# A change to a kernel

A Trainium2 kernel in raw Bass. Each change is traced through the code before it is run; then its result is given, and at the end why.

## The inputs

From the reference program:

~~~python
D_MODEL = 2048
BATCH = 1
SEQ = 256
DEPTH = 1
MEM_LEN = 256
EPS = 1e-6
SG_CHUNK = 128
SG_GROUPS = 8
SG_WIDTH = D_MODEL // 2
SG_GROUP_DIM = SG_WIDTH // SG_GROUPS
GLA_HEADS = 4
GLA_DK = D_MODEL // 2
GLA_DV = D_MODEL
GLA_HEAD_K = GLA_DK // GLA_HEADS
GLA_HEAD_V = GLA_DV // GLA_HEADS
GLA_GATE_RANK = 16
GLA_TAU = 16.0
GLA_CHUNK = 64
GLA_LOG_DECAY_MIN = -1.0
XA_HEADS = 4
XA_HEAD_DIM = 128
XA_WIDTH = XA_HEADS * XA_HEAD_DIM
D_FF = 5632
CONV_WIDTH = 3
IN_SPLITS = (2 * SG_WIDTH, GLA_DK, GLA_DK, GLA_DV, GLA_DV, GLA_GATE_RANK, D_MODEL, D_MODEL)
N_IN = 2 * SG_WIDTH + 2 * GLA_DK + 2 * GLA_DV + GLA_GATE_RANK + 2 * D_MODEL
CHUNK = 64
D_MIX = D_MODEL
ATTN_WIDTH = D_MIX // 2
SSD_WIDTH = D_MIX - ATTN_WIDTH
ATTN_HEAD_DIM = 128
ATTN_Q_HEADS = ATTN_WIDTH // ATTN_HEAD_DIM
ATTN_KV_HEADS = 2
ROPE_THETA = 500000.0
ROPE_PARTIAL_DIV = 4
IDX_HEADS = 16
IDX_HEAD_DIM = 64
IDX_TOPK_MAX = 256
Q_BLOCK = 128
SSD_HEAD_DIM = 64
SSD_HEADS = SSD_WIDTH // SSD_HEAD_DIM
def setup_inputs(seed=0):
    out = dict(first_inputs(seed))
    for name, value in second_inputs(seed + 1).items():
        if name != "x":
            out[name + "_2"] = value
    return out
def setup_inputs(seed=0):
    import zlib
    import numpy as np
    out = dict(_drawn_inputs(seed))
    spreads = {}
    factors = {'conv_b_2': 8.0, 'd_skip_2': 8.0, 'ssd_norm_w_2': 3.147, 'ln_b_2': 5.571, 'sg_ln_b': 2.875}
    for name, (base, spread) in spreads.items():
        noise = np.random.default_rng([zlib.crc32(name.encode()), seed]).standard_normal(out[name].shape)
        drawn = base * np.exp(spread * noise) if base else spread * noise
        out[name] = __import__('jax').numpy.asarray(drawn.astype(out[name].dtype))
    for name, factor in factors.items():
        out[name] = (out[name] * factor).astype(out[name].dtype)
    return out
~~~

## The kernel

This version passes the check below. Parts that the changes do not touch are left out, as marked.

~~~python
import math
import numpy as np
import concourse.bass as bass
from concourse import mybir
F = mybir.dt.float32
R = mybir.dt.float32r
ALU = mybir.AluOpType
ACT = mybir.ActivationFunctionType
AX = mybir.AxisListType
SEQ = 256
D = 2048
KC = D // 128
FF = 5632
EPS = 1e-6
# ... lines 15 to 22 left out
def shape_constants():
# ... lines 24 to 31 left out
    for rot, cc, cs in ((32, C_CA, C_SA), (16, C_CI, C_SI)):
        half = rot // 2
# ... lines 34 to 39 left out
def build(nc, I, cst_d, out_d):
# ... lines 41 to 61 left out
    def tt(out, a, b, op, *w):
        return put("dve", lambda e: e.tensor_tensor(out, a, b, op), w)
    def ts(out, a, s1, op0, s2, op1, *w):
        if op1 is None:
            return put("dve", lambda e: e.tensor_scalar(out, a, s1, None, op0), w)
        return put("dve", lambda e: e.tensor_scalar(out, a, s1, s2, op0, op1), w)
    def stt(out, a, s, b, op0, op1, *w):
        return put("dve", lambda e: e.scalar_tensor_tensor(out=out, in0=a, scalar=s, in1=b, op0=op0, op1=op1), w)
# ... lines 70 to 73 left out
    def recip(out, a, *w):
        return put("dve", lambda e: e.reciprocal(out, a), w)
    def reduce(out, a, op, *w):
        return put("dve", lambda e: e.tensor_reduce(out, a, AX.X, op), w)
    def act(out, a, func, *w, bias=0.0, scale=1.0, accum=None):
        if accum is None:
            return put("act", lambda e: e.activation(out, a, func, bias=bias, scale=scale), w)
        return put("act", lambda e: e.activation(out, a, func, bias=bias, scale=scale, accum_out=accum), w)
# ... lines 82 to 105 left out
    xth = at(XT, [128, KC, 256], R)
    xtl = at(XT + 16, [128, KC, 256], R)
    cst = at(K0, [128, C_END])
    ident = cst[:, C_ID:C_ID + 128]
# ... lines 110 to 114 left out
    VT = at(K0 + 4, [128, 6 * 128])
# ... lines 116 to 118 left out
    dg = at(K0 + 9.25, [128, 256])
# ... lines 120 to 130 left out
    def small(n):
        used[0] += n
        assert used[0] <= 256
        return st[:, used[0] - n:used[0]]
# ... lines 135 to 147 left out
    def group(name, w, kcs, cols, kind, xh, xl, ready, evac, chunk=4, k_off=0):
        groups.append(dict(name=name, w=w, kcs=kcs, cols=cols, kind=kind, xh=xh, xl=xl, ready=ready,
                           evac=evac, chunk=chunk, k_off=k_off))
    T = {}
    hooks = {}
    def hook(name, unit, fn):
        hooks.setdefault((name, unit), []).append(fn)
    def run():
        units = []
        for gi, g in enumerate(groups):
            k = 0
            ui = 0
            while k < g["kcs"]:
                nk = min(g["chunk"], g["kcs"] - k)
                units.append((gi, ui, k, nk))
# ... lines 163 to 167 left out
        landed, hi, lo, done = {}, {}, {}, {}
        set_free = [[], []]
        def dma(n):
# ... lines 171 to 177 left out
            k0 = g["k_off"] + k
            for c0, c in g["cols"]:
                src = g["w"][k0 * 128:(k0 + nk) * 128, c0:c0 + c].rearrange("(k p) c -> p k c", p=128)
# ... lines 181 to 196 left out
        def products(n):
# ... lines 198 to 202 left out
            h3 = wh[s][:, 0:nk * nc_].rearrange("p (k c) -> p k c", c=nc_)
# ... lines 204 to 211 left out
            for b, kk in order:
# ... lines 213 to 215 left out
                    if g["kind"] == "tok":
                        xs_ = slice(b * 128, b * 128 + 128)
                        trio = [(g["xh"][:, kg, xs_], h3[:, kk, :]), (g["xh"][:, kg, xs_], l3[:, kk, :]),
                                (g["xl"][:, kg, xs_], h3[:, kk, :])]
                        for q, (l, r) in enumerate(trio):
                            tok = mm(pset[b][:, 0:nc_], l, r, kg == 0 and q == 0, kg == g["kcs"] - 1 and q == 2, w,
                                     sig=final and q == 2)
                            w = []
                    else:
                        for f in range(2):
                            cs = slice((2 * b + f) * 128, (2 * b + f + 1) * 128)
                            o = pset[b][:, f * 256:(f + 1) * 256]
                            trio = [(h3[:, kk, cs], g["xh"][:, kg, :]), (h3[:, kk, cs], g["xl"][:, kg, :]),
                                    (l3[:, kk, cs], g["xh"][:, kg, :])]
                            for q, (l, r) in enumerate(trio):
                                tok = mm(o, l, r, kg == 0 and q == 0 and f == 0, kg == g["kcs"] - 1 and q == 2, w,
                                         sig=final and f == 1 and q == 2, share=True)
                                w = []
                    if final:
                        toks.append(tok)
            done[n] = tok
            T["pe:" + g["name"]] = tok
# ... lines 238 to 242 left out
        for n in range(min(2, n_units)):
# ... lines 244 to 247 left out
            for fn in hooks.pop(("first", n), []):
                fn()
        for n in range(n_units):
            gi, ui, k, nk = units[n]
            for fn in hooks.pop((groups[gi]["name"], "first" if ui == 0 else None), []):
# ... lines 253 to 263 left out
    def rstd_of(ssq, n, eps, *w):
        k = ssq.shape[-1]
        a, b = small(k), small(k)
        t = ts(a, ssq, 1.0 / n, ALU.mult, eps, ALU.add, *w)
        t = act(b, a, ACT.Sqrt, t)
        c = small(k)
        t = recip(c, b, t)
        return c, t
    def to_features(src, gcol, dst_h, dst_l, ready, kcs, src_ok, dst_ok, k0=0, scaled=None, early=False):
        turned = {}
        def turn_chunks(k2, tbs):
# ... lines 275 to 277 left out
            for j in range(2):
                for tb in tbs:
# ... lines 280 to 282 left out
                    if scaled is None:
                        t = tr(o, i_, fr, src_ok(k2 + j, tb), sig=sig)
                    else:
                        t = mm(o, i_, dg[:, 128 * tb:128 * tb + 128], True, True, fr, src_ok(k2 + j, tb), scaled[tb],
                               sig=sig)
                        T["dgpe"] = t if sig else T.get("dgpe")
# ... lines 289 to 291 left out
        if early:
            for tb in range(2):
                for k2 in range(k0, kcs, 2):
                    turn_chunks(k2, [tb])
        for k2 in range(k0, kcs, 2):
            if not early:
                turn_chunks(k2, [0, 1])
            (bi, b, fr), last = turned[k2]
            if gcol is None:
# ... lines 301 to 303 left out
            else:
                t0 = act(dst_h[:, k2, :], b[:, 0:256], ACT.Copy, last, dst_ok, scale=gcol(k2))
                t1 = act(dst_h[:, k2 + 1, :], b[:, 256:512], ACT.Copy, scale=gcol(k2 + 1))
                l0 = stt(dst_l[:, k2, :], b[:, 0:256], gcol(k2), dst_h[:, k2, :].bitcast(F), ALU.mult, ALU.subtract,
                         t1, dst_ok)
                tl = stt(dst_l[:, k2 + 1, :], b[:, 256:512], gcol(k2 + 1), dst_h[:, k2 + 1, :].bitcast(F), ALU.mult,
# ... lines 310 to 313 left out
    def half_sums(x, tb, hf, junk, ssq, ok, junk_ok):
        j = 2 * tb + hf
        c = slice(1024 * hf, 1024 * hf + 1024)
        return square(junk[:, c], x[:, tb, c], ssq[:, j:j + 1], ok, junk_ok)
    def prenorm_diag(ssq, tb, t):
        s1 = small(1)
        t1 = tt(s1, ssq[:, 2 * tb:2 * tb + 1], ssq[:, 2 * tb + 1:2 * tb + 2], ALU.add, t)
        r, t1 = rstd_of(s1, D, EPS, t1)
        return ts(dg[:, 128 * tb:128 * tb + 128], ident, r, ALU.mult, None, None, t1, T.get("dgpe"), t_id)
    def prenorm_sums(x, junk, ok, junk_ok):
        ssq = small(4)
        t = [half_sums(x, tb, hf, junk, ssq, ok[tb][hf], junk_ok) for tb in range(2) for hf in range(2)]
        T["junkB"] = t
        return ssq, t
    def prenorm_scale(ssq, t):
        return [prenorm_diag(ssq, tb, t[2 * tb:2 * tb + 2]) for tb in range(2)]
    def turn(x, gcol, key, ok, dst_ok, scaled, dst_h=None, dst_l=None, k0=0, k1=KC, early=False):
# ... lines 331 to 337 stand in the diff
            for tb in range(2):
                o = y[:, tb, c]
                if part is None:
                    t = T["dn0"] = vcopy(o, p[tb], done[tb], y_ok())
                    free.append(t)
                    ready.append(t)
                    continue
                acc = part[:, tb * 4 + i:tb * 4 + i + 1]
                if add:
# ... lines 347 to 357 stand in the diff
        return evac
    def postnorm(y, part, x, tag, x_ok):
        ssq = small(2)
        t = reduce(ssq, v3(part, 4), ALU.add, T[tag])
        r, t = rstd_of(ssq, D, EPS, t)
# ... lines 363 to 368 stand in the diff
    t_id = load("act", ident, cst_d[:, 0:128])
    t_pn = load("act", vraw[0:16, 0:128], I["pre_norm_mix"][0].rearrange("(r p) -> r p", p=128))
    act(small(1), ident[:, 0:1], ACT.Sqrt, t_id)
    t_ones = vset(ones, 1.0)
    x_ap = at(DD, [128, 2, D])
    x_src = I["x"][0].rearrange("(b p) d -> p b d", p=128)
    t_x = [[load("sp", x_ap[:, tb, 1024 * hf:1024 * hf + 1024], x_src[:, tb, 1024 * hf:1024 * hf + 1024])
            for hf in range(2)] for tb in range(2)]
    tv = {}
    def vec_rows(e, tile, r0, src, n):
        t = load(e, vraw[r0:r0 + n, tile * 128:(tile + 1) * 128], src.rearrange("(r p) -> r p", p=128))
        tv.setdefault(tile, []).append(t)
    vec_rows("pool", 0, 16, I["gla_b_gate"][0], 8)
    vec_rows("pool", 0, 24, I["gla_norm_g"][0], 4)
# ... lines 383 to 398 left out
    junk0 = at(M, [128, D])
    def first_vectors():
        bi, b, fr = bank()
        tl = put("pe", lambda e, b=b: e.transpose(b[:, 0:16], vraw[0:16, 0:128], ident[0:16, 0:16]), [t_pn, t_id])
# ... lines 403 to 405 left out
    ssq0, t0 = prenorm_sums(x_ap, junk0, t_x, None)
    th0 = prenorm_scale(ssq0, t0)
    def turn_vectors():
        bi, b, fr = bank()
        tl = put("pe", lambda e, b=b: e.transpose(b[:, 0:100], vraw[0:100, 0:128], ident[0:100, 0:100]), [fr, tv[0], t_pn])
# ... lines 411 to 413 left out
        for i in range(4):
            tl = put("pe", lambda e, b=b, i=i: e.transpose(b[:, 128 * i:128 * i + 88],
                                                           vraw[0:88, 128 * (i + 1):128 * (i + 2)], ident[0:88, 0:88]),
# ... lines 417 to 420 left out
        tl = put("pe", lambda e, b=b: e.transpose(b[:, 0:64], vraw[0:64, 640:768], ident[0:64, 0:64]),
# ... lines 422 to 427 left out
    hook("first", 0, lambda: turn(x_ap, gcols(0), "h1", t_x, T["vt0"], th0, k1=8))
    hook("vs0", 1, lambda: turn(x_ap, gcols(0), "h1", t_x, T["vt0"], th0, k0=8))
# ... lines 430 to 444 left out
        def f(p, done):
            r = [act(vs[:, tb, i * 512:(i + 1) * 512], p[tb], ACT.Gelu, done[tb]) for tb in range(2)]
            T["vs%d" % i] = r
            return r
        return f
    def evac_u(i):
        def f(p, done):
            r = [act(uT[:, 4 * i + 2 * b_:4 * i + 2 * b_ + 2, :], v3(p[b_], 256), ACT.Gelu, done[b_]) for b_ in range(2)]
            T["u%d" % i] = r
            return r
        return f
    for i in range(2):
        group("vs%d" % i, w_in, KC, [(1024 + 512 * i, 512)], "tok", xth, xtl, h1, evac_vs(i))
    for i in range(2):
        group("u%d" % i, w_in, KC, [(512 * i, 512)], "feat", xth, xtl, h1, evac_u(i))
# ... lines 460 to 475 left out
    def sg_norm(tb):
        def f():
            tt_ = []
            for i in range(2):
                o = stats[:, tb, 6 * i:6 * i + 6]
                a_ = vs[:, tb, i * 512:(i + 1) * 512]
                tt_.append(put("dve", lambda e, o=o, a_=a_: e.bn_stats(o, a_), [T["vs0"], T["vs1"]]))
            mv = small(2)
            s3 = stats[:, tb, :]
            t = put("dve", lambda e, mv=mv, s3=s3: e.bn_aggr(mv, s3), [tt_])
            r, t2 = rstd_of(mv[:, 1:2], 1.0, EPS, t)
            t3 = ts(vs[:, tb, :], vs[:, tb, :], mv[:, 0:1], ALU.subtract, r, ALU.mult, t2)
            t4 = tt(vs[:, tb, :], vs[:, tb, :], lng, ALU.mult, t3, T["lng"])
            T["vsn%d" % tb] = tt(vs[:, tb, :], vs[:, tb, :], lnb, ALU.add, t4, T["lnb"])
# ... lines 490 to 514 left out
    sig_a = at(M, [128, KC, 256])
    def evac_sig(dst, i, tag, ok):
        def f(p, done):
            r = [act(dst[:, 4 * i + 2 * b_:4 * i + 2 * b_ + 2, :], v3(p[b_], 256), ACT.Sigmoid, done[b_], ok())
                 for b_ in range(2)]
            T[tag + str(i)] = r
            return r
        return f
    for i in range(4):
        group("ma%d" % i, w_in, KC, [(8208 + 512 * i, 512)], "feat", xth, xtl, h1,
              evac_sig(sig_a, i, "sa", lambda: None))
    def evac_pa(i):
        def f(p, done):
            r = []
            for b_ in range(2):
                o = sig_a[:, 4 * i + 2 * b_:4 * i + 2 * b_ + 2, :]
                r.append(tt(o, v3(p[b_], 256), o, ALU.mult, done[b_], T["sa%d" % i]))
            T["ma_%d" % i] = r
            return r
        return f
    for i in range(4):
        group("pa%d" % i, I["w_proj_a"][0], 8, [(512 * i, 512)], "feat", yaTh, yaTl, reader("yaT"), evac_pa(i))
# ... lines 537 to 542 left out
    v_t = at(DD, [128, 2, D])
    og = at(G, [128, 2, D])
    AT = at(A + 8, [128, 4, 512])
    o_t = at(C, [128, 2, D])
    ybTh = at(A, [128, KC, 256], R)
    ybTl = at(G, [128, KC, 256], R)
# ... lines 549 to 554 left out
    group("glr", w_in, KC, [(8192, 128)], "tok", xth, xtl, h1, evac_glr, chunk=16)
    def gate1():
        bi, b, fr = bank()
        for tb in range(2):
# ... lines 559 to 562 left out
    def gate2():
        T["y"] = []
        for d2 in range(0, 8, 2):
# ... lines 566 to 570 left out
            for j in range(2):
                t = ts(bT[:, d2 + j, :], b[:, 256 * j:256 * j + 256], VT[:, 16 + d2 + j:17 + d2 + j], ALU.add, None,
                       None, tl, T["pe:ma1"], T["vt"])
            T["y"].append(t)
# ... lines 575 to 582 left out
    def gate_la():
        t = stt(bT2, bT2, 0.0, tmpG, ALU.min, ALU.subtract, T["log"])
        T["la"] = ts(bT2, bT2, 1.0 / 16.0, ALU.mult, -1.0, ALU.max, t)
    hook("q1", 0, gate_la)
    def gate_scan():
        tb_ = []
        for d in range(8):
            o, i_ = tmpG[:, d * 256:(d + 1) * 256], bT[:, d, :]
            tb_.append(put("dve", lambda e, o=o, i_=i_: e.tensor_tensor_scan(o, scan1, i_, 0.0, ALU.mult, ALU.add),
# ... lines 592 to 594 left out
    def gate_spans():
# ... lines 596 to 598 left out
        for i in range(4):
            own = ts(E[:, :, EO[i] + 64 * i:EO[i] + 64 * i + 64], b3[:, :, 64 * i:64 * i + 64], -1.0, ALU.mult, None, None,
                     tb_, T["pe:pa3"])
            if i:
                last = b3[:, :, 64 * i - 1:64 * i]
                prev = tt(E[:, :, EO[i]:EO[i] + 64 * i], E[:, :, EO[i - 1]:EO[i - 1] + 64 * i],
                          bc(last, [128, 8, 64 * i]), ALU.add, prev)
# ... lines 606 to 617 left out
        def f(p, done):
            r = [vcopy(qT[:, 4 * i + 2 * b_:4 * i + 2 * b_ + 2, :], v3(p[b_], 256), done[b_], T["pe:pa3"])
                 for b_ in range(2)]
            T["q%d" % i] = r
            return r
        return f
    def evac_k(i):
        def f(p, done):
            r = [vcopy(kT[:, 4 * i + 2 * b_:4 * i + 2 * b_ + 2, :], v3(p[b_], 256), done[b_]) for b_ in range(2)]
            T["k%d" % i] = r
            return r
# ... lines 629 to 637 left out
    def gate_k(part):
        def f():
            T.setdefault("ks", []).extend(
                tt(E[:, :, EO[i]:EO[i] + 64 * (i + 1)], E[:, :, EO[i]:EO[i] + 64 * (i + 1)],
                   kT[:, :, 0:64 * (i + 1)], ALU.mult, T["E"], T["k0"], T["k1"]) for i in part)
            if 3 in part:
                z = AT.rearrange("p h (a b) -> p (h a) b", b=256)[64:128, :, 0:64]
                T["ATz"] = vset(z, 0.0, T["ks"])
# ... lines 646 to 648 left out
    def gla_scores(hs):
        def f():
            for h in hs:
# ... lines 652 to 665 left out
                t2 = tt(av[:, :, 64:128], bv[:, :, 64:128], bc(triu[:, 64:128].unsqueeze(1), [128, 2, 64]), ALU.mult)
                t3 = vcopy(AT[:, h, 128:256], b[:, 128:256])
                mfree[bi] = [t3]
                T["AT%d" % h] = [t1, t2, t3]
# ... lines 670 to 673 left out
        def f(p, done):
            r = [vcopy(v_t[:, tb, 512 * i:512 * i + 512], p[tb], done[tb], T["yaT"][6]) for tb in range(2)]
            T["v%d" % i] = r
            return r
        return f
    for i in range(4):
        group("v%d" % i, w_in, KC, [(4096 + 512 * i, 512)], "tok", xth, xtl, h1, evac_v(i))
    ossq = small(8)
    def gla_out(h):
        def f():
            for cb in range(2):
# ... lines 685 to 698 left out
                T["o%d%d" % (cb, h)] = square(junk_o, o, ossq[:, j:j + 1], t, T["junk_ok"])
# ... lines 700 to 702 left out
    def set_junk():
        T["junk_ok"] = T["qs"]
# ... lines 705 to 708 left out
        def f(p, done):
            r = [act(og[:, tb, 512 * i:512 * i + 512], p[tb], ACT.Silu, done[tb], T["b"], T["E"], T["eb"], T["y"]) for tb in range(2)]
            T["og%d" % i] = r
            return r
        return f
    for i in range(4):
        group("og%d" % i, w_in, KC, [(6144 + 512 * i, 512)], "tok", xth, xtl, h1, evac_og(i))
    def gla_rstd():
        T["or"], T["orok"] = rstd_of(ossq, 512, EPS, [T["o%d%d" % (c, h)] for c in range(2) for h in range(4)])
    hook("og1", 0, gla_rstd)
    def gla_gate(h):
        def f():
            for cb in range(2):
                j = cb * 4 + h
                o = o_t[:, cb, 512 * h:512 * h + 512]
                T["yb%d%d" % (cb, h)] = stt(o, o, T["or"][:, j:j + 1], og[:, cb, 512 * h:512 * h + 512], ALU.mult,
                                            ALU.mult, T["orok"], T["og%d" % h])
# ... lines 726 to 730 left out
    def gla_turn(k0):
        def f():
            to_features(o_t, lambda k: VT[:, 24 + k % 4:25 + k % 4], ybTh, ybTl, T.setdefault("ybT", {}), k0 + 4,
                        lambda k, tb: T["yb%d%d" % (tb, k // 4)],
                        [T["yb%d3" % cb] for cb in range(2)] + [T["go3"]], k0)
# ... lines 736 to 738 left out
    sig_b = at(DD, [128, KC, 256])
    for i in range(4):
        group("mb%d" % i, w_in, KC, [(10256 + 512 * i, 512)], "feat", xth, xtl, h1,
# ... lines 742 to 744 left out
    def evac_pb(i):
        def f(p, done):
            r = []
            for b_ in range(2):
                c = slice(4 * i + 2 * b_, 4 * i + 2 * b_ + 2)
                m_ = v3(mt[b_], 256)
                t = tt(m_, v3(p[b_], 256), sig_b[:, c, :], ALU.mult, done[b_], T["sb%d" % i], T.get("mt%d" % b_), T["qs"])
                r.append(t)
                t = tt(m_, m_, sig_a[:, c, :], ALU.add, t, T["ma_%d" % i])
                th = act(xth[:, c, :], m_, ACT.Copy, t, T["pe:mb3"])
                tl_ = tt(xtl[:, c, :], m_, xth[:, c, :].bitcast(F), ALU.subtract, th, T["pe:mb3"])
                T["mt%d" % b_] = tl_
                T["mg"][4 * i + 2 * b_] = T["mg"][4 * i + 2 * b_ + 1] = [th, tl_]
            return r
        return f
    for i in range(4):
        group("pb%d" % i, I["w_proj_b"][0], KC, [(512 * i, 512)], "feat", ybTh, ybTl, reader("ybT"), evac_pb(i))
    xx = at(C, [128, 2, D])
    memTh = at(M, [128, KC, 256], R)
    memTl = at(DD, [128, KC, 256], R)
    junkB = at(B, [128, D])
# ... lines 766 to 768 left out
    def mem_load():
        s = I["mem"][0].rearrange("(b p) d -> p b d", p=128)
        ok = [T["pe:pb0"], T["ybT"][15]]
        T["mem"] = [[t, t] for t in [load("pool", xx[:, tb, :], s[:, tb, :], *ok) for tb in range(2)]]
    hook("pb1", 0, mem_load)
    def mem_sums():
        T["gb1"] = load("pool", gb, on_all(I["post_norm_mix"][0]), T["pe:pb3"])
        T["mems"] = prenorm_sums(xx, junkB, T["mem"], [T["mt0"], T["mt1"]])
    def mem_scale():
        T["memh"] = prenorm_scale(*T["mems"])
    hook("wo0", 0, mem_sums)
    hook("wo0", 2, mem_scale)
    def mem_turn(k0):
        def f():
            turn(xx, gcols(44), "memT", T["mem"], [T["mt0"], T["mt1"]], T["memh"], memTh, memTl, k0, k0 + 4)
            if k0 == 12:
                s = I["x"][0].rearrange("(b p) d -> p b d", p=128)
                T["x"] = [load("pool", xx[:, tb, :], s[:, tb, :], T["memT"][15]) for tb in range(2)]
# ... lines 787 to 789 left out
    gb = at(G, [128, D])
    yA = at(A, [128, 2, D])
    part1 = small(8)
    for i in range(4):
        group("wo%d" % i, I["w_out"][0], KC, [(512 * i, 512)], "tok", xth, xtl, reader("mg"),
              tok_store(yA, i, lambda: T["pe:pb3"], part1, "sq1", gb, lambda: T["gb1"], junk=junk_wo,
                        junk_ok=lambda: T["junkB"]))
# ... lines 797 to 800 left out
    pxT = at(B, [128, 8, 256])
    oxh = at(A + 12, [128, 4, 256], R)
    oxl = at(C + 16, [128, 4, 256], R)
    def norm1a():
        T["x1"] = postnorm(yA, part1, xx, "sq1", T["x"])
        T["x1s"] = prenorm_sums(xx, junkB, T["x1"], T["sq1"])
    def norm1b():
        T["x1h"] = prenorm_scale(*T["x1s"])
# ... lines 809 to 820 left out
    group("xk", I["xa_wk"][0], KC, [(0, 512)], "feat", memTh, memTl, reader("memT"), evac_kx)
    hook("xk", 0, norm1a)
    hook("xk", 1, norm1b)
    hook("xk", 3, lambda: turn(xx, gcols(28), "h2", T["x1"], T["pe:wo3"], T["x1h"], k1=8))
    hook("xq", 0, lambda: turn(xx, gcols(28), "h2", T["x1"], T["pe:wo3"], T["x1h"], k0=8))
    group("xq", I["xa_wq"][0], KC, [(0, 512)], "feat", xth, xtl, reader("h2"), evac_qx)
    group("xv", I["xa_wv"][0], KC, [(0, 512)], "tok", memTh, memTl, reader("memT"), evac_vx)
    XS = 128.0 ** -0.5
    mxx, nmx, sx, rx = small(8), small(8), small(8), small(8)
    def xa_scores():
        tx = []
        for h in range(4):
# ... lines 833 to 837 left out
            t = reduce(mxx[:, 2 * h:2 * h + 2], v3(b, 256), ALU.max, tl)
            t = ts(nmx[:, 2 * h:2 * h + 2], mxx[:, 2 * h:2 * h + 2], -XS, ALU.mult, None, None, t)
            for tb in range(2):
                j = 2 * h + tb
                t2 = act(px[:, j, :], b[:, 256 * tb:256 * tb + 256], ACT.Exp, t, T["h2"][15], bias=nmx[:, j:j + 1],
                         scale=XS, accum=sx[:, j:j + 1])
            mfree[bi] = [t2]
            tx.append(t2)
        t = recip(rx, sx, tx)
        T["px"] = tt(px, px, bc(rx.unsqueeze(2), [128, 8, 256]), ALU.mult, t)
    hook("xv", 1, xa_scores)
    def xa_turn():
        T["pxT"] = []
        for h in range(4):
# ... lines 852 to 857 left out
            t = vcopy(pxT[:, 2 * h:2 * h + 2, :], v3(b, 256), tl, T["h2"][15])
            mfree[bi] = [t]
            T["pxT"].append(t)
    hook("xv", 3, xa_turn)
    T["oxT"] = {}
    def xa_out():
        for h2 in range(0, 4, 2):
            bi, b, fr = bank()
            for j in range(2):
                for mc in range(2):
                    tl = mm(b[:, 256 * j:256 * j + 256], vx[:, mc, (h2 + j) * 128:(h2 + j + 1) * 128],
                            pxT[:, 2 * (h2 + j) + mc, :], mc == 0, mc == 1, fr, T["pxT"], T["vx"],
                            sig=(j == 1 and mc == 1))
                    fr = []
            th = act(oxh[:, h2:h2 + 2, :], v3(b, 256), ACT.Copy, tl)
            tl_ = tt(oxl[:, h2:h2 + 2, :], v3(b, 256), oxh[:, h2:h2 + 2, :].bitcast(F), ALU.subtract, th)
            mfree[bi] = [tl_]
            T["oxT"][h2] = T["oxT"][h2 + 1] = [th, tl_]
    hook("xo0", 0, xa_out)
    yM = at(M, [128, 2, D])
    part2 = small(8)
# ... lines 879 to 885 stand in the diff
    HF = FF // 256
    ach = at(G, [128, HF, 256], R)
    acl = at(G + 22, [128, HF, 256], R)
    cvt = [at(B + 4 * s, [128, 1024]) for s in range(2)]
# ... lines 890 to 898 stand in the diff
    yA2 = at(A, [128, 2, D])
    T["acT"] = {}
    ngr = [0]
    def evac_up(half, i):
        def f(p, done):
            s = ngr[0] % 2
            ngr[0] += 1
            c = cv[s]
            cols = [half * HF + 2 * i, half * HF + 2 * i + 1, 44 + half * HF + 2 * i, 44 + half * HF + 2 * i + 1]
            ok = [T.get("cv%d" % s), T["h3"][15], T["vt2"]]
            r = []
            for b_ in range(2):
                for j in range(2):
                    q = 2 * b_ + j
                    t = act(c[q], p[b_][:, 256 * j:256 * j + 256], ACT.Identity, done[b_], ok,
                            bias=VT[:, 128 + cols[q]:129 + cols[q]], scale=VT[:, 512 + cols[q]:513 + cols[q]])
                for j in range(2):
                    q = 2 * b_ + j
                    t1 = stt(c[q][:, 1:256], p[b_][:, 256 * j:256 * j + 255], VT[:, 384 + cols[q]:385 + cols[q]],
                             c[q][:, 1:256], ALU.mult, ALU.add, t)
                    t2 = stt(c[q][:, 2:256], p[b_][:, 256 * j:256 * j + 254], VT[:, 256 + cols[q]:257 + cols[q]],
                             c[q][:, 2:256], ALU.mult, ALU.add, t1)
                r.append(t2)
# ... lines 922 to 925 left out
            k = slice(2 * i, 2 * i + 2)
            wok = [T["pe:xo3"], T["x2"]] if half == 0 else [T["pe:dn03"]]
            th = act(ach[:, k, :], v3(cu, 256), ACT.Copy, t, wok)
            tl_ = tt(acl[:, k, :], v3(cu, 256), ach[:, k, :].bitcast(F), ALU.subtract, th, wok)
            T["cv%d" % s] = tl_
            T["acT"][(half, 2 * i)] = T["acT"][(half, 2 * i + 1)] = [th, tl_]
            return r
        return f
    part3 = small(8)
    gb3 = at(B, [128, D])
    for half in range(2):
        for i in range(HF // 2):
            c0 = half * HF * 128 + 256 * i
            group("up%d_%d" % (half, i), I["ffn_w_up"][0], KC, [(c0, 256), (FF + c0, 256)], "feat", xth, xtl,
                  reader("h3"), evac_up(half, i))
        for i in range(4):
# ... lines 942 to 948 stand in the diff
    def load_sqrt():
        act(small(1), ones[:, 0:1], ACT.Sqrt, t_ones)
    hook("xo1", 0, load_sqrt)
    hook("dn13", 1, load_sqrt)
    hook("w22", 1, load_sqrt)
    def gb3_load():
        T["yA2"] = T["dn0"]
# ... lines 956 to 965 stand in the diff
    kv = at(B, [128, 2, 512])
    kaT = at(B + 4, [128, 2, 256])
    score = at(B + 6, [128, 2, 256])
    amask = at(C + 16, [128, 2, 256])
    rt = [at(C + 18 + 0.5 * i, [128, 128]) for i in range(4)]
    ki2 = at(G, [128, 2, 128])
    kiT = at(G + 1, [128, 256])
    rl = [at(G + 2 + 2 * i, [128, 512]) for i in range(2)]
    top8 = at(G + 6, [128, 8])
    expa = at(G + 6.5, [128, 16])
    def rope(x3_, half, tb, col_c, col_s, n, ok):
        a, b = x3_[:, :, 0:half], x3_[:, :, half:2 * half]
        cs = bc(cst[:, col_c + tb * half:col_c + (tb + 1) * half].unsqueeze(1), [128, n, half])
        sn = bc(cst[:, col_s + tb * half:col_s + (tb + 1) * half].unsqueeze(1), [128, n, half])
        r_ = [v3(rt[i][:, 0:n * half], half) for i in range(4)]
        t0 = tt(r_[0], a, cs, ALU.mult, ok, T.get("rope"))
        t1 = tt(r_[1], b, sn, ALU.mult)
        t2 = tt(r_[2], b, cs, ALU.mult)
        t3 = tt(r_[3], a, sn, ALU.mult)
        t4 = tt(a, r_[0], r_[1], ALU.subtract, t1, t3)
        T["rope"] = tt(b, r_[2], r_[3], ALU.add, t3)
        return [t4, T["rope"]]
    def evac_small(p, done):
        r = []
        T["dtr"] = [tt(dt_[:, 16 * tb:16 * tb + 16], p[tb][:, 112:128], dtb, ALU.add, done[tb], t_dtb) for tb in range(2)]
        for tb in range(2):
            t0 = vcopy(ki2[:, tb, 0:64], p[tb][:, 0:64], done[tb])
            t1 = ts(widx[:, 16 * tb:16 * tb + 16], p[tb][:, 64:80], 1.0 / 32.0, ALU.mult, None, None)
            t2 = rope(ki2[:, tb:tb + 1, 0:64], 8, tb, C_CI, C_SI, 1, t0)
            T["ki%d" % tb] = vcopy(ki2[:, tb, 64:128], ki2[:, tb, 0:64], t2)
# ... lines 996 to 1003 stand in the diff
        s_, w_, q_ = dl1, do1, dtm2
        t = ts(s_, dtmp, 2.0, ALU.add, None, None, z)
        t = recip(s_, s_, t)
        t = tt(s_, s_, dtmp, ALU.mult, t)
        t = tt(w_, s_, s_, ALU.mult, t)
        t = ts(q_, w_, 1.0 / 17.0, ALU.mult, None, None, t)
        for n in range(15, 1, -2):
            t = stt(q_, q_, 1.0 / n, w_, ALU.add, ALU.mult, t)
        t = stt(q_, q_, 1.0, s_, ALU.add, ALU.mult, t)
        d1 = q_
        t = ts(q_, q_, 2.0, ALU.mult, None, None, t)
        T["dt"] = t = stt(dt_, dt_, 0.0, d1, ALU.max, ALU.add, t)
# ... lines 1016 to 1022 stand in the diff
            for tb in range(2):
                o = qi[:, tb, 512 * i:512 * i + 512]
                t = vcopy(o, p[tb], done[tb], T["h4"][15])
                r.append(t)
# ... lines 1027 to 1034 stand in the diff
            tl = tr(b[:, tb * 128:tb * 128 + 128], ki2[:, tb, :], fr, T["ki0"], T["ki1"], sig=(tb == 1))
# ... lines 1036 to 1042 stand in the diff
                bi, b, fr = bank()
                for j in range(2):
                    for tb in range(2):
                        tl = tr(b[:, 256 * j + 128 * tb:256 * j + 128 * tb + 128], qi[:, tb, (p2 + j) * 128:(p2 + j + 1) * 128],
                                fr, T["qi%d0" % i], T["qi%d1" % i], sig=(j == 1 and tb == 1))
                        fr = []
                t = vcopy(qiT[:, p2:p2 + 2, :], v3(b, 256), tl)
                mfree[bi] = [t]
                T["qiT%d" % p2] = T["qiT%d" % (p2 + 1)] = t
        return f
    hook("qi1", 1, turn_qi(0))
    hook("kv", 1, turn_qi(1))
    def index_scores(qb, q4):
        def f():
# ... lines 1057 to 1059 left out
            for par in range(2):
# ... lines 1061 to 1067 left out
                tls.append(tl)
            for par in range(2):
# ... lines 1070 to 1073 left out
                for j in range(2):
# ... lines 1075 to 1077 left out
                    if h == 0:
                        t = ts(o, r3[:, j, 0:nk], w_, ALU.mult, None, None, t, T["wi"], T["h4"][15], T["x3"])
                    else:
                        t = stt(o, r3[:, j, 0:nk], w_, o, ALU.mult, ALU.add, t, T["sc%d" % qb])
# ... lines 1082 to 1086 left out
    def choose(qb, part):
        def f():
            nk = 128 * (qb + 1)
            s_ = score[:, qb, 0:nk]
            if part == 0:
                own = score[:, qb, 128 * qb:128 * qb + 128]
                T["w%d" % qb] = tt(own, own, m64, ALU.add, T["sc%d" % qb])
            t = T["w%d" % qb]
            for _ in range(4):
                t = put("dve", lambda e: e.max(top8, s_), [t])
                t = put("dve", lambda e: e.match_replace(s_, top8, s_, GONE), [t])
            if part == 1:
                am = amask[:, qb, 0:nk]
                t = ts(am, s_, -2.0e38, ALU.is_gt, -BIG, ALU.mult, t, T["rope"], T["sqdone"])
            T["w%d" % qb] = t
# ... lines 1102 to 1106 left out
    def sqd():
        T["sqdone"] = T["sq3"][-1]
    hook("xb0", 0, sqd)
    def evac_kv(p, done):
        r = []
        for tb in range(2):
            t = vcopy(kv[:, tb, :], p[tb], done[tb], T["x3"])
            r.append(t)
            T["kv%d" % tb] = rope(v3(kv[:, tb, 0:256], 128), 16, tb, C_CA, C_SA, 2, t) + [t]
        return r
    group("kv", w2, KC, [(1024, 512)], "tok", xth, xtl, h4, evac_kv)
# ... lines 1118 to 1128 left out
    def evac_xb(i):
        def f(p, done):
            r = []
            for b_ in range(2):
# ... lines 1133 to 1136 left out
                for j in range(2):
                    c = 4 * i + 2 * b_ + j
                    for tap in range(1, 4):
                        wc = VT[:, 640 + 16 * (3 - tap) + c:640 + 16 * (3 - tap) + c + 1]
                        t = stt(xb[:, c, tap:256], p[b_][:, 256 * j:256 * j + 256 - tap], wc, xb[:, c, tap:256],
                                ALU.mult, ALU.add, t)
                r.append(t)
# ... lines 1144 to 1147 left out
    for i in range(4):
        group("xb%d" % i, w2, KC, [(4688 + 512 * i, 512)], "feat", xth, xtl, h4, evac_xb(i))
# ... lines 1150 to 1156 left out
        def f():
            for c2 in range(4 * i, 4 * i + 4, 2):
                bi, b, fr = bank()
                for j in range(2):
                    for tb in range(2):
                        tl = tr(b[:, 256 * tb + 128 * j:256 * tb + 128 * j + 128], xb[:, c2 + j, 128 * tb:128 * tb + 128], fr,
                                T["xb%d" % c2], T["xb%d" % (c2 + 1)], sig=(j == 1 and tb == 1))
                        fr = []
                t = vcopy(xs[:, :, c2 * 128:c2 * 128 + 256], v3(b, 256), tl, T["pe:dn13"])
                mfree[bi] = [t]
                T["xsT%d" % c2] = tl
                T["xs%d" % (c2 // 2)] = t
# ... lines 1169 to 1172 left out
        def f():
            d3 = bc(dt_[:, 16 * tb:16 * tb + 16].unsqueeze(2), [128, 16, 64])
            T["xdt%d" % tb] = tt(v3(xdt[:, tb, :], 64), v3(xs[:, tb, :], 64), d3, ALU.mult,
                                 [T["xs%d" % j] for j in range(4)], T["dt"])
            k3 = bc(dsk.unsqueeze(2), [128, 16, 64])
            T["ys%d" % tb] = tt(v3(xs[:, tb, :], 64), v3(xs[:, tb, :], 64), k3, ALU.mult, T["xdt%d" % tb], t_dsk)
# ... lines 1179 to 1196 left out
    def ssd_steps(g):
        def f():
            r = []
            for j in range(4):
                h = 4 * g + j
                a0, a1 = adt[:, h:h + 1], adt[:, 16 + h:16 + h + 1]
                ok = [T["adt"], T["cbpe"], T.get("srpe")]
                r.append(ts(sr[:, j, 0:128], triu, a0, ALU.mult, None, None, ok))
                r.append(ts(sr[:, j, 128:256], ones, a0, ALU.mult, None, None, t_ones))
                r.append(ts(sr[:, j, 256:384], triu, a1, ALU.mult, None, None))
            T["sr"] = r
        return f
    def ssd_decays(g):
        def f():
            tw = []
            for j2 in range(0, 4, 2):
# ... lines 1213 to 1219 left out
                tw.append(t)
# ... lines 1221 to 1230 left out
        def f():
            T["W"] = tt(Wm, Wm, bc(cbm[:, g:g + 1, :], [128, 4, 384]), ALU.mult, T["dec"], T["cb%d" % g])
        return f
    def ssd_y(g):
        def f():
# ... lines 1236 to 1245 left out
            t = tt(y_, v3(b, 256), y_, ALU.add, tl, T["ys0"], T["ys1"])
# ... lines 1247 to 1261 left out
    def evac_q2(i):
        def f(p, done):
            r = []
            for tb in range(2):
                o = qa[:, tb, 512 * i:512 * i + 512]
                t = vcopy(o, p[tb], done[tb])
                r.append(t)
                T["qa%d%d" % (i, tb)] = rope(v3(o, 128), 16, tb, C_CA, C_SA, 4, t)
            return r
        return f
    for i in range(2):
        group("q2%d" % i, w2, KC, [(512 * i, 512)], "tok", xth, xtl, h4, evac_q2(i))
    def turn_q(i):
        def f():
            for p2 in range(4 * i, 4 * i + 4, 2):
                bi, b, fr = bank()
                for j in range(2):
                    for tb in range(2):
                        tl = tr(b[:, 256 * j + 128 * tb:256 * j + 128 * tb + 128], qa[:, tb, (p2 + j) * 128:(p2 + j + 1) * 128],
                                fr, T["qa%d0" % i], T["qa%d1" % i], sig=(j == 1 and tb == 1))
                        fr = []
                t = vcopy(qaT[:, p2:p2 + 2, :], v3(b, 256), tl)
                mfree[bi] = [t]
                T["qaT%d" % p2] = T["qaT%d" % (p2 + 1)] = t
                T["qatr"] = tl
# ... lines 1287 to 1315 left out
        def f():
            for kb in range(qb + 1):
                for h4_ in (0, 4):
                    bi, b, fr = bank()
                    for j in range(4):
                        tl = tr(b[:, 128 * j:128 * j + 128], pa[:, h4_ + j, 128 * kb:128 * kb + 128], fr, T["pa"], sig=(j == 3))
                        fr = []
                    t = vcopy(paT[:, kb, 128 * h4_:128 * h4_ + 512], b, tl, T.get("opv"))
                    mfree[bi] = [t]
            T["paTd"] = t
            T["paT"] = tl
# ... lines 1327 to 1348 left out
        def f(p, done):
            r = []
            for tb in range(2):
                o = zs[:, tb, 512 * i:512 * i + 512]
                r.append(act(o, p[tb], ACT.Silu, done[tb], T["sc1"], T["w1"], T["adt"]))
            T["zs%d" % i] = r
            return r
# ... lines 1356 to 1361 left out
        def f():
            for tb in range(2):
                y_ = xs[:, tb, 512 * i:512 * i + 512]
                t = tt(y_, y_, zs[:, tb, 512 * i:512 * i + 512], ALU.mult, T["zs%d" % i], [T["y%d" % g] for g in range(4)])
                for g in (2 * i, 2 * i + 1):
                    T["gs%d%d" % (tb, g)] = square(junk_g, xs[:, tb, 256 * g:256 * g + 256],
                                                   gssq[:, 4 * tb + g:4 * tb + g + 1], t, T["wpe"])
# ... lines 1369 to 1373 left out
        for tb in range(2):
# ... lines 1375 to 1380 left out
        def f(p, done):
            r = []
            for b_ in range(2):
                c = slice(4 * i + 2 * b_, 4 * i + 2 * b_ + 2)
                t = act(zt[b_] if i else zk[b_], p[b_], ACT.Silu, done[b_], T["gs13"] if i else T["wpe"], T["W"])
                r.append(t)
                T["za%d%d" % (i, b_)] = t
            return r
# ... lines 1389 to 1418 left out
        def f(p, done):
            r = []
            for tb in range(2):
                o = y5[:, tb, 512 * i:512 * i + 512]
                t = stt(o, xx[:, tb, 512 * i:512 * i + 512], ALPHA, p[tb], ALU.mult, ALU.add, done[tb], T["x3"], T["opv"],
                        T["paT"])
                r.append(t)
                so = bst[:, tb, 6 * i:6 * i + 6]
                T["bs%d%d" % (tb, i)] = put("dve", lambda e, so=so, o=o: e.bn_stats(so, o), [t])
            return r
# ... lines 1429 to 1435 left out
    for tb in range(2):
# ... lines 1437 to 1440 left out
        for hf in range(2):
# ... lines 1442 to 1476 left out
def kernel(**inputs):
# ... lines 1478 to 1487 left out
    cst = nc.dram_tensor("in_shape_constants", c.shape, F, kind="ExternalInput").ap()
# ... lines 1489 to 1492 left out
~~~

## The check

Each version is built for the chip and then run in the instruction-level simulator with its race detector on. The run must end, and the outputs must be finite and agree with the reference within bounds. A version can fail by a data race, a semaphore race, a deadlock, NaN or inf, wrong values, a read of memory that it has not written, or a refusal by the build. The simulator fills memory that was never written with NaN and refuses most reads of bytes that still belong to an earlier tile.

## Change 1, to the kernel above

~~~diff
--- before.py
+++ after.py
@@ -331,7 +331,8 @@
         T.setdefault(key, {})
         to_features(x, gcol, xth if dst_h is None else dst_h, xtl if dst_l is None else dst_l, T[key], k1,
                     lambda k, tb: ok[tb][k // 8], dst_ok, k0, scaled, early)
-    def tok_store(y, i, y_ok, part=None, tag=None, g=None, g_ok=None, add=False, junk=None, junk_ok=None):
+    def tok_store(y, i, y_ok, part=None, tag=None, g=None, g_ok=None, add=False, junk=None, junk_ok=None,
+                  tail=None):
         c = slice(i * 512, (i + 1) * 512)
         def evac(p, done):
             free, ready = [], []
@@ -347,11 +348,17 @@
                     t = tt(o, p[tb], o, ALU.add, done[tb], y_ok())
                     free.append(t)
                     t = square(junk, o, acc, t, junk_ok())
+                    if tail is not None:
+                        tail(tb, None, mid=True)
                     t2 = tt(o, o, g[:, c], ALU.mult, t, g_ok())
                 else:
                     t = square(junk, p[tb], acc, done[tb], junk_ok())
+                    if tail is not None:
+                        tail(tb, None, mid=True)
                     t2 = tt(o, p[tb], g[:, c], ALU.mult, t, g_ok(), y_ok())
                     free.append(t2)
+                if tail is not None:
+                    tail(tb, [t, t2])
                 ready += [t, t2]
             T.setdefault(tag, []).extend(ready)
             return free
@@ -363,6 +370,56 @@
         return [[stt(x[:, tb, 1024 * hf:1024 * hf + 1024], y[:, tb, 1024 * hf:1024 * hf + 1024], r[:, tb:tb + 1],
                      x[:, tb, 1024 * hf:1024 * hf + 1024], ALU.mult, ALU.add, t, x_ok) for hf in range(2)]
                 for tb in range(2)]
+    def entrance(y, part, x, tag, sums):
+        ok = T[tag] = [[None, None], [None, None]]
+        ssq = small(4)
+        sq, rs = {}, {}
+        def half(tb, hf):
+            c = slice(1024 * hf, 1024 * hf + 1024)
+            ok[tb][hf] = stt(x[:, tb, c], y[:, tb, c], rs[tb][0], x[:, tb, c], ALU.mult, ALU.add, rs[tb][1])
+        def square_half(tb, hf):
+            if sums:
+                sq[tb, hf] = half_sums(x, tb, hf, junkB, ssq, ok[tb][hf], T["pe:xv"])
+        def root(s, *w):
+            a, b = small(1), small(1)
+            t = ts(a, s, 1.0 / D, ALU.mult, EPS, ALU.add, *w)
+            return b, act(b, a, ACT.Sqrt, t)
+        def inverse(b, t):
+            c = small(1)
+            return c, recip(c, b, t)
+        def diag_root(tb):
+            s = small(1)
+            return root(s, tt(s, ssq[:, 2 * tb:2 * tb + 1], ssq[:, 2 * tb + 1:2 * tb + 2], ALU.add, sq[tb, 0], sq[tb, 1]))
+        def diag(tb, r):
+            c, t = inverse(*r)
+            T[tag + "h"][tb] = ts(dg[:, 128 * tb:128 * tb + 128], ident, c, ALU.mult, None, None, t, T["dgpe"])
+        def tail(tb, w, mid=False):
+            if mid:
+                if tb == 1:
+                    half(0, 1)
+                return
+            s = small(1)
+            r = root(s, reduce(s, part[:, 4 * tb:4 * tb + 4], ALU.add, w))
+            if tb == 0:
+                rs[0] = inverse(*r)
+                half(0, 0)
+                return
+            square_half(0, 0)
+            if ok[0][1] is None:
+                half(0, 1)
+            rs[1] = inverse(*r)
+            half(1, 0)
+            square_half(0, 1)
+            if sums:
+                T[tag + "h"] = [None, None]
+                r0 = diag_root(0)
+            square_half(1, 0)
+            half(1, 1)
+            square_half(1, 1)
+            if sums:
+                diag(0, r0)
+                diag(1, diag_root(1))
+        return tail
     def on_all(vec):
         return vec.partition_broadcast(128)
     vraw = at(B, [128, 6 * 128])
@@ -879,7 +936,7 @@
     for i in range(4):
         group("xo%d" % i, I["xa_wo"][0], 4, [(512 * i, 512)], "tok", oxh, oxl, reader("oxT"),
               tok_store(yM, i, lambda: T["pe:xv"], part2, "sq2", gb, lambda: T["gb2"], junk=junk_xo,
-                        junk_ok=lambda: T["pxT"]))
+                        junk_ok=lambda: T["pxT"], tail=entrance(yM, part2, xx, "x2", True) if i == 3 else None))
     def gb2_load():
         T["gb2"] = load("pool", gb, on_all(I["post_norm_xa"][0]), T["x1"])
     hook("xq", 0, gb2_load)
@@ -890,9 +947,6 @@
     cv = [[cvt[s][:, 256 * j:256 * j + 256] for j in range(4)] for s in range(2)]
     gate_up = [[cvt[s][:, 512 * j:512 * j + 512] for j in range(2)] for s in range(2)]
     def norm2():
-        T["x2"] = postnorm(yM, part2, xx, "sq2", T["x1"])
-        sums = prenorm_sums(xx, junkB, T["x2"], [T["pe:xo0"]])
-        T["x2h"] = prenorm_scale(*sums)
         turn(xx, gcols(60), "h3", T["x2"], T["pe:xq"], T["x2h"], k1=8, early=True)
     def norm2b():
         turn(xx, gcols(60), "h3", T["x2"], T["pe:xq"], T["x2h"], k0=8)
@@ -942,7 +996,7 @@
             group("dn%d%d" % (half, i), I["ffn_w_down"][0], HF, [(512 * i, 512)], "tok", ach, acl,
                   (lambda half: lambda k: T["acT"][(half, k)])(half),
                   tok_store(yA2, i, lambda: T["yA2"], part3, "sq3", gb3, lambda: T["gb3"], True, junk_dn,
-                            lambda: T["pe:xo3"]) if half else tok_store(yA2, i, lambda: T["h3"][15]),
+                            lambda: T["pe:xo3"], entrance(yA2, part3, xx, "x3", False) if i == 3 else None) if half else tok_store(yA2, i, lambda: T["h3"][15]),
                   k_off=half * HF)
     hook("up0_0", "first", norm2)
     hook("up0_0", 1, norm2b)
@@ -956,10 +1010,11 @@
         T["gb3"] = load("pool", gb3, on_all(I["post_norm_ffn"][0]), T["cv0"], T["cv1"])
     hook("dn10", 1, gb3_load)
     w2 = I["w_in_2"][0]
-    def norm3():
-        T["x3"] = t = postnorm(yA2, part3, xx, "sq3", T["x2"])
-        T["h4"] = {}
-        to_features(xx, None, xth, xtl, T["h4"], KC, lambda k, tb: t[tb], T["pe:up1_10"])
+    def norm3(k0):
+        def f():
+            to_features(xx, None, xth, xtl, T.setdefault("h4", {}), k0 + 8, lambda k, tb: T["x3"][tb][k // 8],
+                        T["pe:up1_10"], k0, early=k0 == 0)
+        return f
     h4 = reader("h4")
     qi = at(A, [128, 2, 1024])
     qiT = at(A + 8, [128, 8, 256])
@@ -996,8 +1051,6 @@
             r.append(t1)
         T["wi"] = r
         return r
-    group("kiw", w2, KC, [(3584, 80), (6704, 48)], "tok", xth, xtl, h4, evac_small, chunk=16)
-    hook("kiw", 0, norm3)
     def softplus():
         t = act(dtmp, dt_, ACT.Abs, T["dtr"])
         z = act(dtmp, dtmp, ACT.Exp, t, scale=-1.0)
@@ -1016,7 +1069,7 @@
         ta = act(expa, alog, ACT.Exp, t_alog)
         t = tt(v3(adt, 16), v3(dt_, 16), bc(expa.unsqueeze(1), [128, 2, 16]), ALU.mult, t, ta)
         T["adt"] = ts(adt, adt, -1.0, ALU.mult, None, None, t)
-    hook("qi0", 0, softplus)
+    hook("qi1", 0, softplus)
     def evac_qi(i):
         def f(p, done):
             r = []
@@ -1027,8 +1080,11 @@
                 T["qi%d%d" % (i, tb)] = rope(v3(o, 64), 8, tb, C_CI, C_SI, 8, t)
             return r
         return f
-    for i in range(2):
-        group("qi%d" % i, w2, KC, [(2560 + 512 * i, 512)], "tok", xth, xtl, h4, evac_qi(i))
+    group("qi0", w2, KC, [(2560, 512)], "tok", xth, xtl, h4, evac_qi(0))
+    hook("qi0", "first", norm3(0))
+    hook("qi0", 1, norm3(8))
+    group("kiw", w2, KC, [(3584, 80), (6704, 48)], "tok", xth, xtl, h4, evac_small, chunk=16)
+    group("qi1", w2, KC, [(3072, 512)], "tok", xth, xtl, h4, evac_qi(1))
     def turn_ki():
         bi, b, fr = bank()
         for tb in range(2):
@@ -1036,7 +1092,7 @@
             fr = []
         T["kiT"] = vcopy(kiT, b[:, 0:256], tl)
         mfree[bi] = [T["kiT"]]
-    hook("qi0", 2, turn_ki)
+    hook("qi1", 2, turn_ki)
     def turn_qi(i):
         def f():
             for p2 in range(4 * i, 4 * i + 4, 2):
~~~

### Trace

1. The diff, hunk by hunk:
   - `tok_store` gains `tail`, called after each square (`mid=True`) and after each gain multiply.
   - `entrance` is new. It takes statistics columns from `small`, writes `xx` halves, `junkB` and `dg`, and sets `T[tag]` and `T[tag + "h"]`.
   - `xo3` passes `entrance(yM, part2, xx, "x2", True)`.
   - `norm2` loses `postnorm`, `prenorm_sums` and `prenorm_scale`.
   - `dn13` passes `entrance(yA2, part3, xx, "x3", False)`.
   - `norm3` becomes two parts of eight chunks.
   - The group order becomes qi0, kiw, qi1.
   - `softplus` and `turn_ki` move to qi1, units 0 and 2.

2. Do the call positions match? In the dn call the values after `gb3` are `lambda: T["gb3"]`, `True`, `junk_dn`, `lambda: T["pe:xo3"]`, then the entrance. These bind to g_ok, add, junk, junk_ok and tail. The conditional evaluates the entrance only for half = 1, i = 3, so `T["x3"]` is created once. Its None entries are filled in by the dn13 evacuation, before any printed reader runs.

3. Tail order for xo3.
   - tb 0: the mid call does nothing. The tail then reduces `part[:, 0:4]`, takes the root and inverse, and calls half(0,0).
   - tb 1: the mid call runs half(0,1). The tail then reduces `part[:, 4:8]` and takes the root, followed by square(0,0), the inverse, half(1,0), square(0,1), diag_root(0), square(1,0), half(1,1), square(1,1) and the two diags.
   - `ok[0][1] is None` is false by then, so no half is added twice. `rs[0]` exists before both tb 0 halves, and `rs[1]` before both tb 1 halves. Every token waited on was issued earlier, so these waits form no cycle.

4. Does the reduce see all four columns? Column `tb*4+i` is written by `square` in groups 0 to 3. The old code waited for all of `T["sq2"]`; the new one waits for `[t, t2]` of the last group. The `square` body is left out, but all its calls go through one helper and so to one engine. The Trainium skill's PSUM page states strict FIFO for the ScalarE and VectorE queues, and t is the last square for that tb. In each group t2 also waits for that group's t, and the last t2 is later on VectorE than all earlier ones. The columns are therefore complete under either engine.

5. Does `half` read a finished y? Columns 0 to 1023 of y come from groups 0 and 1, and columns 1024 to 2047 from groups 2 and 3, all by VectorE `tt`. The stt waits for `rs[tb][1]`, a recip issued after t2 of group 3 for that tb. That also covers the dropped `x_ok`: x1 and x2 were written by much earlier VectorE stt instructions.

6. Write after read on `xx`: the h2 (later h3) transposes read it on the PE, and the x1 (later x2) squares read it too. The reduce waits for a square that waits for `done[tb]` (in dn13, through the add) of a matmul issued after those transposes. The root in the chain follows the older squares, and their results were already consumed by the diagonal. Nothing printed reads `xx` between those transposes and the new write. Ordered.

7. `junkB` now waits for `T["pe:xv"]`, formerly `T["pe:xo0"]`. `pxT` sits at the same address B, and `xa_out` reads it on the PE from hook xo0, after xv's last product. Is that read unguarded? The explicit wait alone would not cover it. However, square_half(0,0) also waits for `ok[0][0]`, whose chain runs recip, sqrt, reduce, the square in the evacuation, and `done[0]` of xo3. That product comes after xa_out's matmuls on the in-order PE. The VectorE write of `pxT` precedes it too. The overlap is closed by the chain.

8. `dg`: diag waits for `T["dgpe"]`, set by the last signalled scaled matmul of h2, which is issued by xq's hook. `ident` no longer has `t_id` as a wait, but VectorE passed that wait for the first diagonal. The h3 matmuls wait for `scaled[tb]`, that is `T["x2h"][tb]`, and both entries are filled before hook up0_0 "first". The previous `norm2` ran at that hook and needed xo3's `sq2`, so xo3's evacuation is already issued there.

9. Scalar columns. The old norm2 took 8 + 4 + 8 = 20. The new x2 entrance takes 4 + 2·4 + 2·4 = 20. The old norm3 took 8, the new x3 takes 4 + 8 = 12. Growth is four columns against `used[0] <= 256`. Several allocations are left out, so the total cannot be formed.

10. norm3(0) with `early=True` covers k2 = 0, 2, 4, 6 for tb 0, then tb 1, so four banks are open at once. The h3 turn with k1=8 already holds four in the same way. Here `scaled` is None, so `tr` is used, and each output is a separate 128-column slice with no accumulation. Source waits are `T["x3"][tb][k // 8]`: index 0 for chunks 0 to 7, and 1 for 8 to 15. norm3(8) runs at qi0 unit 1. Unit 0 needs chunks 0 to 3, unit 1 needs 4 to 7, unit 2 begins at 8, so each is entered in `T["h4"]` first. `T["pe:up1_10"]` is still the last reader of `xth` and `xtl`, since HF // 2 = 11.

11. qi0 now evacuates first. `qi` occupies A to A+8, over `yA2`. The copy waits for `T["h4"][15]`, whose transposes wait for both upper halves of x3, and x3[1][1] is the last VectorE reader of yA2. The square reads of yA2 precede their t2. `rt` at C+18 lies over the end of `oxl`, whose PE reads ended with xo3. `T.get("rope")` is None on the first call, which is allowed. `junk_dn`'s placement is left out; 512 fp32 columns are 2 KiB, and dn13's squares are finished before h4 in any case.

12. Producer order: kiw's evacuation gives `T["dtr"]`, `T["wi"]` and `T["ki0/1"]`, before softplus at qi1 unit 0 and turn_ki at unit 2. turn_qi(0) at qi1 unit 1 has `T["qi00"]` from the first group. `ki2` and `expa` at G overlie `ach`. Their writers wait for, or follow on the same queue, a wait for kiw's PE completion, which is after dn13. Column ranges 2560 and 3072 match 2560 + 512·i. Hooks in left-out lines that need `T["adt"]` or `T["kiT"]` cannot be placed.

13. The riskiest new access is the `junkB` write under the weaker `T["pe:xv"]`, closed by `ok[0][0]` through `done[0]` of xo3. The remaining uncertainty is four more scalar columns and left-out hooks or temporaries around softplus. No failure follows from the printed lines, so a pass is forecast.

Verdict before the run: it passes the check (chance of passing: 88 in 100).

### Result

The version passed the check.

## Why change 1 passed

A near version failed with a data race:

~~~text
PsumBankConflict: PSUM bank conflict (core 0): DVE READ(ps10) and the earlier Activation READ(ps10) both use PSUM bank 2, partitions 0-31, and nothing orders them: the earlier instruction is Activation instruction #235 and engine DVE is only synchronized with Activation instructions through #234.
Prior Instruction I-1921 : ACT Activation wait:S[s_act]>=227 out=[dt.float32@b66_114_set:[[512, 128], [1, 512]], dt.float32@b15_63_set+21:[[256, 128], [1, 1]]] in=[dt.float32@ps10_set:[[512, 128], [1, 512]], 0, 1, 0] func=ActivationFunctionType.Square  update:S[s_act]++1
[cut]
~~~

From that version to this one:

~~~diff
--- before.py
+++ after.py
@@ -353,7 +353,9 @@
                     t2 = tt(o, o, g[:, c], ALU.mult, t, g_ok())
                 else:
-                    t2 = tt(o, p[tb], g[:, c], ALU.mult, done[tb], g_ok(), y_ok())
                     t = square(junk, p[tb], acc, done[tb], junk_ok())
-                    free += [t, t2]
+                    if tail is not None:
+                        tail(tb, None, mid=True)
+                    t2 = tt(o, p[tb], g[:, c], ALU.mult, t, g_ok(), y_ok())
+                    free.append(t2)
                 if tail is not None:
                     tail(tb, [t, t2])
~~~

The easiest place to break is the non-`add` branch of `tok_store`, where two engines read the same PSUM tile `p[tb]`: `square` on ScalarE and the gain multiply `tt` on VectorE. In this version `t = square(junk, p[tb], acc, done[tb], junk_ok())` comes first, and `t2 = tt(o, p[tb], g[:, c], ALU.mult, t, g_ok(), y_ok())` waits for `t`. The two reads of one bank are therefore ordered, and `free.append(t2)` is enough to release the bank.

In the near version the multiply was written first and waited for `done[tb]`, `g_ok()` and `y_ok()`, and the square waited for `done[tb]` and `junk_ok()`; `done[tb]` is the matmul's completion, and neither read waited for the other. The message names this kind of pair: `DVE READ(ps10)` against an Activation `Square` reading `ps10`, bank 2, with the DVE synchronized only through Activation #234 while the Square is #235. The lines between the versions put `t` in the multiply's waits.

The rule is in both the message and the Trainium skill's PSUM page: two engines may not access one bank and quadrant at once, reads against reads included. The page reports that such a ScalarE and VectorE read pair raises the collision error and mostly returns wrong data.

The tail inserted between the two reads touches only SBUF: `half(0, 1)` reads `y` and `x`, so it opens no third bank access.

On a chip. No chip run of this version is shown, and a pass in the simulator leaves that open.

The trace in hindsight. The forecast was right. No step settled the place that the near version broke: the bank `p[tb]` read by `square` and by the gain multiply. Step 4 came nearest with "t2 also waits for that group's t", but used it only for the statistics columns. Steps 5 to 8 closed the other new orders by explicit chains. The pass settles, for the simulator, the doubt about four more `small` columns and the left-out hooks around `softplus`. Steps 4, 11 and 12 leaned partly on left-out lines.

To carry over. When a PSUM evacuation with one ScalarE read and one VectorE read of the same tile is reordered, check that the second read waits for the first and not only for the matmul, since two reads of one bank also collide.
